# A change to a kernel

A Trainium2 kernel in raw Bass. Each change is traced through the code before it is run; then its result is given, and at the end why.

## The inputs

From the reference program:

~~~python
D_MODEL = 1024
BATCH = 1
SEQ = 256
DEPTH = 2
CONV_WIDTH = D_MODEL // 2
CONV_HEADS = 8
CONV_K = 3
POOL_WIDTH = D_MODEL // 2
POOL_WINDOWS = (2, 4, 8, 16)
POOL_GROUPS = len(POOL_WINDOWS)
POOL_GROUP_DIM = POOL_WIDTH // POOL_GROUPS
MIX_WIDTH = CONV_WIDTH + POOL_WIDTH
IN_COLS = 4 * CONV_WIDTH + 2 * POOL_WIDTH
NORM_EPS = 1e-6
N_MIXERS = 4
HEAD_DIM = 64
Q_BLOCK = 128
D_FF = 2816
EPS = 1e-6
NEG = -1e30
FORCE = 1e9
NSA_HQ = 16
NSA_HKV = 4
CMP_BLOCK = 32
CMP_STRIDE = 16
CMP_HIDDEN = 256
SEL_BLOCK = 64
SEL_TOPK = 16
NSA_WINDOW = 512
NSA_IN = NSA_HQ * HEAD_DIM + 6 * NSA_HKV * HEAD_DIM + 3 * NSA_HQ
DIFF_H = 8
DIFF_IN = 3 * DIFF_H * 2 * HEAD_DIM
GDN_H = 8
GDN_DK = 128
GDN_DV = 128
GDN_CONV = 4
GDN_CHUNK = 64
GDN_QKV = GDN_H * (2 * GDN_DK + GDN_DV)
GDN_IN = GDN_QKV + 2 * GDN_H + GDN_H * GDN_DV
SWA_HQ = 16
SWA_HKV = 4
SWA_WINDOW = 128
SWA_IN = (SWA_HQ + 2 * SWA_HKV) * HEAD_DIM
f32 = jnp.float32
_drawn_inputs = setup_inputs
def setup_inputs(seed=0):
    out = dict(first_inputs(seed))
    for name, value in second_inputs(seed + 1).items():
        if name != "x":
            out[name + "_2"] = value
    return out
def setup_inputs(seed=0):
    import zlib
    import numpy as np
    out = dict(_drawn_inputs(seed))
    spreads = {}
    factors = {'g_post': 2.785,
     'ffn1_norm_2': 5.364,
     'mix_norm_2': 3.338,
     'ffn2_norm_2': 6.351,
     'nsa_q_norm_2': 8.0,
     'nsa_k_norm_2': 8.0,
     'nsa_cmp_pos_2': 8.0,
     'diff_q_norm_2': 5.885,
     'diff_k_norm_2': 7.162,
     'diff_subln_2': 7.621}
    for name, (base, spread) in spreads.items():
        noise = np.random.default_rng([zlib.crc32(name.encode()), seed]).standard_normal(out[name].shape)
        drawn = base * np.exp(spread * noise) if base else spread * noise
        out[name] = __import__('jax').numpy.asarray(drawn.astype(out[name].dtype))
    for name, factor in factors.items():
        out[name] = (out[name] * factor).astype(out[name].dtype)
    return out
~~~

## The kernel

This version passes the check below. Parts that the changes do not touch are left out, as marked.

~~~python
import math
from contextlib import ExitStack
import concourse.bass as bass
from concourse import mybir
from concourse.alu_op_type import AluOpType as ALU
F32 = mybir.dt.float32
F32R = mybir.dt.float32r
I32 = mybir.dt.int32
ACT = mybir.ActivationFunctionType
AX = mybir.AxisListType
P = 128
T = 256
TT = T // P
D = 1024
KD = D // P
# ... lines 16 to 20 left out
DFF = 2816
NPAIR = DFF // 256
# ... lines 23 to 34 left out
SPL = 3
# ... lines 36 to 43 left out
OUT1_ORDER = [2, 3, 0, 1]
# ... lines 45 to 47 left out
CONV_NSA, CONV_NSA_O, CONV_DIFF, CONV_DIFF_O = 3, 4, 7, 8
OUT_BLK, OUT_NSA, OUT_DIFF = (0, 1), 3, 6
OUT_FFN = {0: 2, 1: 4, 2: 5, 3: 7}
class Tally:
    def __init__(self, sem):
        self.sem, self.n, self.it, self.per = sem, 0, None, 0
# ... lines 54 to 57 left out
    def value(self, n):
        return n if self.it is None else n + self.it * self.per
def stream_items():
# ... lines 61 to 68 left out
    for c in OUT1_ORDER:
        items.append(("w", "out1", 0, c))
        if c != OUT1_ORDER[0]:
# ... lines 72 to 78 left out
    items += [("w", "out1", 1, c) for c in OUT1_ORDER]
    def ffn(q):
        got = []
        for j in range(NPAIR):
# ... lines 83 to 85 left out
        return got + [("w", "fout", q, NPAIR - 1)]
# ... lines 87 to 89 left out
    items += [("w", "nsao", c) for c in range(4)]
    items += ffn(1) + ffn(2)
    items += [("w", "diff", c) for c in range(12)]
    items += [("w", "diffo", c) for c in range(4)]
    items += ffn(3)
    return items
def two_blocks_kernel(nc, a, out):
    ctx = ExitStack()
    with ctx:
# ... lines 99 to 102 left out
        x = sb("x", [P, TT, D])
        xn = sb("xn", [P, TT, D])
# ... lines 105 to 111 left out
        sT_hi = sb("sT_hi", [P, KD, T], F32R)
        sT_lo = sb("sT_lo", [P, KD, T], F32R)
# ... lines 114 to 116 left out
        bias_c = sb("bias_c", [P, TT, HQ, NCMP])
        dist = sb("dist", [P, T])
        dist_c = sb("dist_c", [P, TT, NCMP])
# ... lines 120 to 161 left out
        cmp_hi, cmp_lo = (v.rearrange("p k t -> p (k t)")[:, 0:1920]
                          .rearrange("p (k m n) -> p k m n", k=2, m=CMP_TILES) for v in (sT_hi, sT_lo))
        cmp_flat = [v.rearrange("p k t -> p (k t)") for v in (sT_hi, sT_lo)]
# ... lines 165 to 172 left out
        gates = sb("gates", [P, TT, NGATE])
# ... lines 174 to 179 left out
        wtmp = proj[:, TT * NSA_IN:TT * NSA_IN + 512]
        whi_f, hT_hi_f, sT_hi_f, cmp_hi_f = (v.bitcast(F32) for v in (whi[:, :, :], hT_hi[:, :, :], sT_hi[:, :, :], cmp_hi))
        acc = ctx.enter_context(nc.psum_tensor("acc", [P, 8, 512], F32))
# ... lines 183 to 192 left out
        chunk_used = sem("chunk_used")
# ... lines 194 to 197 left out
        mod_ps = sem("mod_ps")
        diag_ready = sem("diag_ready")
        gate_ps = sem("gate_ps")
        gate_sb = sem("gate_sb")
        x_ready = sem("x_ready")
        ss_ready = sem("ss_ready")
# ... lines 204 to 206 left out
        feat_ready = sem("feat_ready")
# ... lines 208 to 211 left out
        y_ps = sem("y_ps")
# ... lines 213 to 215 left out
        dve_step = sem("dve_step")
# ... lines 217 to 250 left out
        w_raw = [r for r, it in enumerate(items) if it[0] == "w"]
        w_at = {items[r][1:]: w for w, r in enumerate(w_raw)}
# ... lines 253 to 259 left out
        def source(item):
            if item[0] == "ada":
                return col_chunk(a["w_ada"][item[1]], item[2] * CC)
            kind, *at = item[1:]
            if kind == "in1":
                return col_chunk(a["w_in"][at[0]], at[1] * CC)
            if kind == "out1":
                return row_chunk(a["w_out"][at[0]], at[1])
            if kind == "fin":
                return col_chunk(ffn_in[at[0]], at[2] * DFF + at[1] * CC)
            if kind == "fout":
                return row_chunk(ffn_out[at[0]], at[1])
            if kind == "nsa":
                return col_chunk(a["nsa_w_in_2"][0], at[0] * CC, NGATE if at[0] == 10 else CC)
            if kind == "cmp":
                return a["nsa_cmp_w1_2"][0, at[0]].rearrange("(k p) n -> p k n", p=P)[:, at[1] * 8:at[1] * 8 + 8, :]
            if kind == "nsao":
                return row_chunk(a["nsa_w_out_2"][0], at[0])
            if kind == "diff":
# ... lines 279 to 285 left out
        out_last = [w_at[k] for k in (("out1", 0, 1), ("out1", 1, 1), ("fout", 0, 10), ("nsao", 3), ("fout", 1, 10),
                                      ("fout", 2, 10), ("diffo", 3), ("fout", 3, 10))]
        def bank_complete(eng, o, k):
            if k < 3:
                eng.wait_ge(y_ps, 3 * o + k + 1)
            else:
                eng.wait_ge(chunk_used, out_last[o] + 1)
        def pair_at(j):
            return 3 * j - 1 if j else 0
        def landed_value(r, it=0):
# ... lines 296 to 298 left out
        def _(sp):
# ... lines 300 to 323 left out
            while r < len(items):
                if items[r][1] == "fin":
                    ffn_loads(items[r][2], r)
                    r += 3 * NPAIR
# ... lines 328 to 332 left out
            for tt in range(TT):
                sp.wait_ge(x_ready, 2 * 7 + tt + 1)
                sp.dma_start(out[0].rearrange("(t p) n -> p t n", p=P)[:, tt], x[:, tt, :]).then_inc(out_stored, 16)
            sp.wait_ge(out_stored, 16 * TT)
        @block.gpsimd
        def _(pool):
# ... lines 339 to 375 left out
            step(nc.gpsimd.iota(dist_c[:, :, :], pattern=[[P, TT], [-16, NCMP]], base=-31, channel_multiplier=1,
                                allow_small_or_imprecise_dtypes=True))
            def pooling(l):
                p0 = pf[:, 16:20, :]
                src, dst = p0, pool_a
                for g, d in enumerate((1, 2, 4, 8)):
                    step(nc.gpsimd.tensor_copy(dst[:, g:4, 0:d], src[:, g:4, 0:d]))
                    step(nc.gpsimd.tensor_tensor(dst[:, g:4, d:T], src[:, g:4, d:T], src[:, g:4, 0:T - d], ALU.add))
                    src, dst = dst, (pool_b if dst is pool_a else pool_a)
                for g, w in enumerate(WINDOWS):
# ... lines 386 to 405 left out
            pool.wait_ge(x_ready, 4)
            for h in range(HQ):
# ... lines 408 to 412 left out
                step(nc.gpsimd.affine_select(out=bias_c[:, :, h, :], in_=bias_c[:, :, h, :], compare_op=ALU.is_ge,
                                             fill=NEG, base=-31, pattern=[[P, TT], [-16, NCMP]],
# ... lines 415 to 427 left out
            nc.gpsimd.affine_select(out=dist_c[:, :, :], in_=dist_c[:, :, :], compare_op=ALU.is_ge, fill=0.0,
                                    base=-31, pattern=[[P, TT], [-16, NCMP]],
                                    channel_multiplier=1).then_inc(bias_ready, 1)
        nsa_steps = [(b, hkv, tt) for b in ("sel", "win") for hkv in range(HKV) for tt in range(TT)]
        nsa_steps += [("cmp", half, tt) for half in range(2) for tt in range(TT)]
        diff_steps = [("diff", hp, tt) for hp in range(DIFF_H // 2) for tt in range(TT)]
        NS = len(nsa_steps)
        att_steps = nsa_steps + diff_steps
        NA = len(att_steps)
        pj = proj[:, 0:TT * NSA_IN].rearrange("p (t n) -> p t n", t=TT)
        vblk = pj[0:8 * NCMP, :, 1024:1536]
        pd = proj[:, :].rearrange("p (t n) -> p t n", t=TT)
# ... lines 440 to 443 left out
        def _(act):
# ... lines 445 to 449 left out
            def split_hi(w, it=0, n=CH):
                r = w_raw[w]
                act.wait_ge(raw_landed[r % RAW], landed_value(r, it))
                if w >= SPL:
                    act.wait_ge(chunk_used, it * 6 + (w - SPL + 1))
                nc.scalar.activation(whi[:, w % SPL, 0:n], raw[:, r % RAW, 0:n], ACT.Copy).then_inc(hi_ready, 1)
            def split_to(w):
# ... lines 457 to 464 stand in the diff
                    act.sem_inc(ss_ready, 1)
            def to_features(f, dst, scale=None, shift=None):
                for kt in range(KD):
                    if kt % 2 == 0:
                        act.wait_ge(turned, 4 * f + kt // 2 + 1)
                    src = acc[:, kt // 2, (kt % 2) * T:(kt % 2) * T + T]
                    if shift is not None:
                        nc.scalar.activation(h1[:, kt, :], src, ACT.Identity, bias=shift(kt), scale=scale(kt))\
                          .then_inc(feat_hi, 1)
                    elif scale is not None:
# ... lines 475 to 477 left out
            def ffn(q):
                w0 = w_at[("fin", q, 0, 0)]
                def silu_pair(j, it=0):
                    act.wait_ge(chunk_used, it * 6 + (w0 + pair_at(j) + 1))
                    act.wait_ge(gated, it * 2 + (NPAIR * q + j))
                    nc.scalar.activation(silu_a[:, j % 2, :], acc[:, (2 * j) % 4, :], ACT.Silu).then_inc(silu_ready, 1)
                for j in range(2):
                    split_to(w0 + pair_at(j) + LEAD)
                    silu_pair(j)
                split_to(w0 + 4 + LEAD)
# ... lines 488 to 493 left out
                split_to(w0 + 29 + LEAD)
                silu_pair(10)
                split_to(w0 + 31 + LEAD)
            def evict(n, w, dst, func=ACT.Copy, width=None):
                act.wait_ge(chunk_used, w + 1)
                src = acc[:, n % 4, :]
                if width is not None:
                    src = src.rearrange("p (t n) -> p t n", t=TT)[:, :, 0:width]
                nc.scalar.activation(dst, src, func).then_inc(proj_ready, 1)
            act.wait_ge(c_ps, 1)
            nc.scalar.activation(cact[:, :], acc[:, 7, 0:KD], ACT.Silu).then_inc(cact_ready, 1)
            nc.scalar.activation(lam_s[:, 7:8], acc[:, 7, 0:1], ACT.Copy).then_inc(silu_ready, 1)
            for l in range(2):
                if l == 0:
                    act.wait_ge(x_landed, 16)
                    for tt in range(TT):
# ... lines 510 to 517 stand in the diff
                for n, c in enumerate(IN1_ORDER):
                    w = w_at[("in1", l, c)]
                    split_to(w + LEAD)
                    func = ACT.Silu if c in (6, 7, 10, 11) else ACT.Copy
                    evict(n, w, proj[:, c * 512:(c + 1) * 512], func)
                act.wait_ge(gate_ps, l + 1)
                nc.scalar.activation(gate_row[:, :], acc[:, 4:6, :].rearrange("p b n -> p (b n)"), ACT.Copy)\
                  .then_inc(gate_sb, 1)
                for c in OUT1_ORDER[:3]:
                    split_to(w_at[("out1", l, c)] + LEAD)
                for tt in range(TT):
                    bank_complete(act, l, 2 * tt + 1)
                    step(nc.scalar.activation(scratch[:, tt * D:(tt + 1) * D],
# ... lines 531 to 540 stand in the diff
            def turn_out(n, dst, gain, who):
                for b in range(n):
                    yield b
            def attention(first, last):
                for i in range(first, last + 4):
                    if i >= first + 4 and att_steps[i - 4][0] == "diff":
                        j = i - 4
# ... lines 548 to 554 left out
                        if j >= NA - TT:
# ... lines 556 to 558 left out
                    if first + 2 <= i < last + 2:
# ... lines 560 to 562 left out
                        if j >= first + 2:
                            act.wait_ge(pv_ps, j - 1)
                        if s[0] == "cmp":
                            nc.scalar.activation(pT[0:8 * NCMP, j % 2, 0:P], acc[0:8 * NCMP, 4, 0:P], ACT.Copy)\
                              .then_inc(pT_act, 1)
                        else:
                            n = (4 if s[0] != "diff" else 2) * nk(s)
# ... lines 570 to 575 stand in the diff
                        b = i % 3
                        if s[0] == "cmp":
                            nc.scalar.activation(sc[:, b, 0:8 * NCMP], sc[:, b, 0:8 * NCMP], ACT.Exp)\
                              .then_inc(probs, 1)
                        else:
                            for m in range(4):
                                v = sc[:, b, m * nk(s):(m + 1) * nk(s)]
                                ins = nc.scalar.activation(v, v, ACT.Exp, bias=nmax[:, b, m:m + 1],
# ... lines 584 to 590 stand in the diff
                split_to(w + LEAD)
                if n in (8, 9):
                    tt = n - 8
                    act.wait_ge(proj_ready, 24 + 8)
                    act.wait_ge(cmpr_ready, 2)
                    if tt:
                        act.wait_ge(sq_free, 1)
# ... lines 598 to 601 left out
                if c in (4, 5):
                    act.wait_ge(chunk_used, w + 1)
                    for tt in range(TT):
# ... lines 605 to 620 left out
            split_to(w_at[("cmp", 0, 0)] + LEAD)
# ... lines 622 to 624 left out
            for kv in range(2):
                for half in range(2):
                    split_to(w_at[("cmp", kv, half)] + LEAD)
            for kv in range(2):
                act.wait_ge(chunk_used, w_at[("cmp", kv, 1)] + 1)
# ... lines 630 to 652 left out
            for e in range(2):
                half = slice(e * DH, (e + 1) * DH)
                nc.scalar.activation(kblk[half, :, e * NCMP:(e + 1) * NCMP],
                                     acc[half, 4, P:P + HKV * NCMP].rearrange("p (h n) -> p h n", h=HKV), ACT.Copy,
                                     scale=colB[half, B_NK:B_NK + 1]).then_inc(cmp_sb, 1)
            attention(0, NS)
            to_features(CONV_NSA_O, sT_hi)
            for c in range(3):
# ... lines 661 to 667 stand in the diff
                split_to(min(w + LEAD, w_at[("diff", 11)]))
                if n in (8, 9):
                    tt = n - 8
                    act.wait_ge(proj_ready, 35 + 8)
                    if tt:
                        act.wait_ge(sq_free, 2 + tt)
                    nc.scalar.activation(scratch[:, 0:2 * D], pd[:, tt, 0:2 * D], ACT.Square).then_inc(qsq_ready, 1)
# ... lines 675 to 683 left out
            attention(NS, NA)
            to_features(CONV_DIFF_O, sT_hi, scale=lambda kt: gsub[:, 0:1])
            for c in range(3):
                split_to(w_at[("diffo", c)] + LEAD)
            ffn_all(3)
        @block.vector
        def _(dve):
# ... lines 691 to 719 left out
            def stream_to(w):
                end = w_raw[min(w, NW - 1)] + 1
                while raw_at[0] < end:
                    r = raw_at[0]
                    if items[r][0] == "ada":
                        accumulate_ada(r, items[r][1], items[r][2])
                    else:
                        split_lo(r, size(items[r]), w_raw.index(r))
                    raw_at[0] += 1
# ... lines 729 to 740 left out
            def normalise(n_ss, tiles=range(TT)):
                for tt in tiles:
                    dve.wait_ge(ss_ready, n_ss + tt + 1)
                    rsqrt(rs[:, tt:tt + 1], stat[:, tt:tt + 1], 1, 1.0 / D)
                    nc.vector.tensor_scalar(xn[:, tt, :], x[:, tt, :], rs[:, tt:tt + 1], None, ALU.mult)\
                      .then_inc(xn_ready, 1)
            def to_features(f, dst_hi, dst_lo, scale=None):
                for kt in range(KD):
                    if kt % 2 == 0:
                        dve.wait_ge(feat_hi, 8 * f + kt + 2)
                    src = acc[:, kt // 2, (kt % 2) * T:(kt % 2) * T + T]
                    if scale is not None:
                        nc.vector.scalar_tensor_tensor(out=dst_lo[:, kt, :], in0=src, scalar=scale(kt),
                                                       in1=dst_hi[:, kt, :], op0=ALU.mult, op1=ALU.subtract)\
                          .then_inc(feat_ready, 1)
# ... lines 756 to 762 stand in the diff
                        xv = x[:, tt, nh * 512:(nh + 1) * 512]
                        ins = nc.vector.scalar_tensor_tensor(out=xv, in0=acc[:, 4 + 2 * tt + nh, :], scalar=factor,
                                                             in1=xv, op0=ALU.mult, op1=ALU.add)
# ... lines 766 to 772 stand in the diff
                    dve.wait_ge(silu_ready, it * 2 + (NPAIR * q + j + 2))
                    dve.wait_ge(chunk_used, it * 6 + (w0 + pair_at(j) + 2))
                    dve.wait_ge(s_ready, it * 2 + (8 + NPAIR * q + j))
                    nc.vector.tensor_tensor(sact[:, :], silu_a[:, j % 2, :], acc[:, (2 * j + 1) % 4, :],
                                            ALU.mult).then_inc(gated, 1)
                    dve.wait_ge(gated, it * 2 + (NPAIR * q + j + 2))
                    at = slice(2 * (j % 2), 2 * (j % 2) + 2)
                    sv = sact.rearrange("p (k t) -> p k t", t=T)
                    step(nc.vector.tensor_copy(sT_hi[:, at, :], sv))
                    nc.vector.tensor_tensor(sT_lo[:, at, :], sv, sT_hi_f[:, at, :], ALU.subtract).then_inc(s_ready, 1)
                for j in range(2):
                    stream_to(w0 + pair_at(j) + 1 + LEAD)
                    gate_pair(j)
                stream_to(w0 + 4 + LEAD)
# ... lines 787 to 796 left out
                stream_to(w0 + 30 + LEAD)
                gate_pair(10)
                stream_to(w0 + 31 + LEAD)
# ... lines 800 to 805 left out
            normalise(0, [0])
            ada_chunks(1)
            normalise(0, [1])
# ... lines 809 to 814 left out
            def modulation(l, part):
                dve.wait_ge(mod_ps, 2 * l + part + 1)
                if part == 0:
                    step(nc.vector.tensor_tensor(mod[:, 0:16], acc[:, 6 if l == 0 else 0, 0:16], colB[:, 24 * l:24 * l + 16], ALU.add))
                    step(nc.vector.tensor_copy(shift1[:, l, :], mod[:, 0:8]))
                    step(nc.vector.scalar_tensor_tensor(out=gain1[:, l, :], in0=mod[:, 8:16], scalar=1.0,
                                                        in1=colA[:, A_GPRE + 8 * l:A_GPRE + 8 * l + 8], op0=ALU.add,
                                                        op1=ALU.mult))
                    dve.sem_inc(diag_ready, 1)
                else:
                    step(nc.vector.tensor_tensor(mod[:, 16:24], acc[:, 4, 16:24],
                                                 colB[:, 24 * l + 16:24 * l + 24], ALU.add))
                    step(nc.vector.tensor_tensor(gate_col[:, :], mod[:, 16:24],
                                                 colA[:, A_GPOST + 8 * l:A_GPOST + 8 * l + 8], ALU.mult))
                    for kt in range(KD):
                        ins = nc.vector.tensor_scalar(diag[:, kt * P:(kt + 1) * P], ident[:, :],
                                                      gate_col[:, kt:kt + 1], None, ALU.mult)
                        step(ins)
                    dve.sem_inc(diag_ready, 2)
            def y_split(k0, n):
                for k in range(k0, k0 + n, 2):
                    step(nc.vector.tensor_copy(sT_hi[:, k:k + 2, :], y1[:, k:k + 2, :]))
                    nc.vector.tensor_tensor(sT_lo[:, k:k + 2, :], y1[:, k:k + 2, :], sT_hi_f[:, k:k + 2, :],
                                            ALU.subtract).then_inc(s_ready, 1)
            n_ss = 0
            x_updates = 0
            n_proj = 0
            for l in range(2):
                if l == 0:
# ... lines 844 to 852 stand in the diff
                    nc.vector.tensor_tensor(hT_lo[:, kt, :], h1[:, kt, :], hT_hi_f[:, kt, :], ALU.subtract)\
                      .then_inc(feat_ready, 1)
                for n, c in enumerate(IN1_ORDER):
                    stream_to(w_at[("in1", l, c)] + LEAD)
                    if n == 0 and l == 0:
                        dve.wait_ge(consts_ready, 1)
                        step(nc.vector.reciprocal(pos1[:, :], pos1[:, :]))
                        for g, w in enumerate(WINDOWS):
# ... lines 861 to 879 left out
                    if n == 6:
                        modulation(l, 1)
# ... lines 882 to 886 left out
                    dve.wait_ge(proj_ready, n_proj + 11 + hf)
                    step(nc.vector.tensor_tensor(y1[:, 2 * hf:2 * hf + 2, :], v1[:, 2 * hf:2 * hf + 2, :],
                                                 pf[:, 4 + 2 * hf:6 + 2 * hf, :], ALU.mult))
                    y_split(2 * hf, 2)
                n_proj += 12
                for c in OUT1_ORDER[:3]:
# ... lines 893 to 916 stand in the diff
                O = acc[:, 6 + j % 2, :]
                if s[0] == "cmp":
                    half, tt = s[1:]
                    step(nc.vector.reciprocal(rw[:, 0:8], psums[:, j % 4, 0:8]))
                    step(nc.vector.tensor_tensor(
                        rw[:, 0:8], rw[:, 0:8],
# ... lines 923 to 931 left out
                tt, nh, h0 = s[2], 4, 4 * s[1]
                ps = psums[:, j % 4, 0:nh]
                gv = gates[:, tt, 3 * h0:3 * (h0 + nh)].rearrange("p (h e b) -> p e h b", e=2, b=3)[:, :, :, br]
                step(nc.vector.reciprocal(rw[:, 0:nh], ps))
                rv = rw[:, 0:nh].rearrange("p (e h) -> p e h", e=2)
                step(nc.vector.tensor_tensor(rv, rv, gv, ALU.mult))
                ov = xn[:, tt, h0 * DH:(h0 + nh) * DH].rearrange("p (h e d) -> p e h d", e=2, d=DH)
# ... lines 939 to 945 left out
                else:
                    step(ins)
                    nc.vector.tensor_tensor(ov, ov, wtmp[:, 0:nh * DH].rearrange("p (e h d) -> p e h d", e=2, d=DH),
                                            ALU.add).then_inc(combined, 1)
                dve.wait_ge(combined, j + 1)
            def attention(first, last):
                for i in range(first, last + (4 if first == 0 else 1)):
                    if i >= first + 4 and first == 0:
                        combine(i - 4)
                    if i < last:
# ... lines 956 to 988 left out
                    if first < i <= last:
# ... lines 990 to 999 left out
                        elif s[0] == "diff":
# ... lines 1001 to 1005 left out
                                                                scalar=lam_s[:, 5:6], in1=ps[:, 0:2], op0=ALU.mult,
                                                                op1=ALU.mult))
                            for h in range(2):
                                ins = nc.vector.scalar_tensor_tensor(out=pv[:, h, :], in0=pv[:, 2 + h, :],
                                                                     scalar=ps[:, 8 + h:9 + h], in1=pv[:, h, :],
                                                                     op0=ALU.mult, op1=ALU.add)
# ... lines 1012 to 1019 stand in the diff
                if n == 4:
                    for kv in range(2):
                        for hb in range(2):
                            dve.wait_ge(kc_ps, 2 * kv + hb + 1)
                            step(nc.vector.tensor_copy(
                                kcT[DH:P, kv, 2 * hb:2 * hb + 2, 0:T - 1],
# ... lines 1026 to 1047 left out
                if n == 10:
                    for tt in range(TT):
# ... lines 1050 to 1059 left out
            stream_to(w_at[("cmp", 0, 0)] + LEAD)
# ... lines 1061 to 1064 left out
            stream_to(w_at[("cmp", 0, 1)] + LEAD)
            stream_to(w_at[("cmp", 1, 0)] + LEAD)
            stream_to(w_at[("cmp", 1, 1)] + LEAD)
# ... lines 1068 to 1089 left out
                    acc[0:8 * NCMP, 7, f * DH:(f + 1) * DH].unsqueeze(1).to_broadcast(shape),
                    vmask[:, :].unsqueeze(2).to_broadcast(shape), ALU.mult).then_inc(vblk_ready, 1)
            dve.wait_ge(bias_ready, 1)
            attention(0, NS)
            for tt in range(TT):
                dve.sem_inc(xn_ready, 1)
# ... lines 1096 to 1107 stand in the diff
                stream_to(w_at[("diff", min(n + LEAD, 11))])
                if n in (8, 9):
                    tt = n - 8
                    dve.wait_ge(qsq_ready, 4 + tt + 1)
                    step(nc.vector.tensor_reduce(out=stat[:, 32 * tt:32 * tt + 32],
                                                 in_=scratch[:, 0:2 * D].rearrange("p (g d) -> p g d", d=DH),
                                                 axis=AX.X, op=ALU.add))
# ... lines 1115 to 1117 left out
                for tt in range(TT if n == 10 else 0):
# ... lines 1119 to 1121 left out
            for b in (5, 7, 1, 3):
                dve.wait_ge(qk_turned, 8 + DIFF_BANKS.index(b) + 1)
                dst = (qT if b < 4 else kT)[:, 2 * (b % 4):2 * (b % 4) + 2, :]
                gcol = gq[:, 1:2] if b < 4 else colB[:, B_DK:B_DK + 1]
                nc.vector.tensor_scalar(dst, acc[:, b, :].rearrange("p (h t) -> p h t", h=2), gcol, None,
                                        ALU.mult).then_inc(qk_dve, 1)
            dve.wait_ge(gexp_ready, 3)
# ... lines 1129 to 1134 stand in the diff
                                             in_=scratch[:, tt * D:(tt + 1) * D].rearrange("p (g d) -> p g d", d=P),
                                             axis=AX.X, op=ALU.add))
                rsqrt(rs[:, 8 * tt:8 * tt + 8], stat[:, 8 * tt:8 * tt + 8], 8, 1.0 / P)
                ov = xn[:, tt, :].rearrange("p (h d) -> p h d", d=P)
                ro = rs[:, 8 * tt:8 * tt + 8].unsqueeze(2).to_broadcast([P, DIFF_H, P])
                nc.vector.tensor_tensor(ov, ov, ro, ALU.mult).then_inc(xn_ready, 1)
# ... lines 1141 to 1147 stand in the diff
            def turn(f):
                for tt in range(TT):
                    pe.wait_ge(xn_ready, 2 * f + tt + 1)
                    for kt in range(KD):
                        ins = nc.tensor.transpose(acc[:, kt // 2, (kt % 2) * T + tt * P:(kt % 2) * T + tt * P + P],
                                                  xn[:, tt, kt * P:(kt + 1) * P], ident[:, :])
                        if tt == 1 and kt % 2 == 1:
                            ins.then_inc(turned, 1)
            def chunk_ready(w, it=0):
                pe.wait_ge(raw_done, it * 6 + (w_raw[w] + 1))
            def cols_by_tokens(w, bank, it=0, first=None):
                s = w % SPL
                hi = whi[:, s, :].rearrange("p (k n) -> p k n", k=8)
                lo = wlo[:, s, :].rearrange("p (k n) -> p k n", k=8)
                for ft in range(2):
                    o = acc[:, bank, ft * T:(ft + 1) * T]
                    cs = slice(ft * P, (ft + 1) * P)
                    for kt in range(KD):
                        if first is not None and ft == 0 and kt % 2 == 0:
                            pe.wait_ge(feat_ready, 8 * first + kt + 2)
                        nc.tensor.matmul(o, hi[:, kt, cs], hT_hi[:, kt, :], start=kt == 0, stop=False)
                        nc.tensor.matmul(o, hi[:, kt, cs], hT_lo[:, kt, :], start=False, stop=False)
                        ins = nc.tensor.matmul(o, lo[:, kt, cs], hT_hi[:, kt, :], start=False, stop=kt == KD - 1)
                ins.then_inc(chunk_used, 1)
            def tokens_by_cols(w, bank, n=CC, first=None):
                s = w % SPL
                hi = whi[:, s, 0:8 * n].rearrange("p (k n) -> p k n", k=8)
                lo = wlo[:, s, 0:8 * n].rearrange("p (k n) -> p k n", k=8)
                for tt in range(TT):
                    o = acc[:, bank, tt * T:tt * T + n]
                    ts = slice(tt * P, (tt + 1) * P)
                    for kt in range(KD):
                        if first is not None and tt == 0 and kt % 2 == 0:
                            pe.wait_ge(feat_ready, 8 * first + kt + 2)
                        nc.tensor.matmul(o, hT_hi[:, kt, ts], hi[:, kt, :], start=kt == 0, stop=False)
# ... lines 1183 to 1205 stand in the diff
            pe.wait_ge(params_landed, 16 * N_PARAMS)
            nc.tensor.transpose(acc[:, 4, 0:A_N], rowsA[0:A_N, :], ident[0:A_N, 0:A_N])
            nc.tensor.transpose(acc[:, 5, 0:B_N], rowsB[0:B_N, :], ident[0:B_N, 0:B_N]).then_inc(cols_ready, 1)
            def sum_modulation(l, part):
                pe.wait_ge(ada_ready, 2 * l + part)
                b = 4 if part else 0
                for j in (range(0, 16) if part == 0 else range(16, 24)):
# ... lines 1213 to 1216 left out
                pe.wait_ge(raw_done, r + 1)
                for j in (2 * r, 2 * r + 1):
                    ins = nc.tensor.matmul(acc[:, 6, j:j + 1], acc_ada[:, j * P:(j + 1) * P], ones[:, 0:1],
                                           start=True, stop=True)
                if r == 4:
                    turn(0)
            ins.then_inc(mod_ps, 1)
# ... lines 1224 to 1229 stand in the diff
                    chunk_ready(w)
                    if n >= 4:
                        pe.wait_ge(proj_ready, n_proj + n - 3)
                    cols_by_tokens(w, n % 4, first=l if n == 0 else None)
                    if n == 6:
                        pe.wait_ge(wsmall_landed, 48)
# ... lines 1236 to 1241 left out
                        sum_modulation(l, 1)
                    if n == 10:
                        pe.wait_ge(diag_ready, 3 * (l + 1) if l == 0 else 6)
                        for nh in range(2):
                            ins = nc.tensor.matmul(acc[:, 4 + nh, :], ones[:, :], diag[:, nh * 512:(nh + 1) * 512],
                                                   start=True, stop=True)
# ... lines 1248 to 1258 stand in the diff
            def ffn(q, n_s):
                f = CONV_FFN[q]
                turn(f)
                w0 = w_at[("fin", q, 0, 0)]
                def in_chunk(j, half, it=0):
                    w = w0 + pair_at(j) + half
# ... lines 1265 to 1275 stand in the diff
                    if j:
                        down(0)
                with pe.Fori(0, 4) as it:
                    for j in (2, 3):
                        in_chunk(j, 0, it)
                        in_chunk(j, 1, it)
# ... lines 1282 to 1289 stand in the diff
                n = nk(s)
                if s[0] == "cmp":
                    pe.wait_ge(cmp_sb, 3)
                    for p4 in range(4):
                        pair = 4 * s[1] + p4
                        ins = nc.tensor.matmul(acc[:, b, p4 * 2 * n:(p4 + 1) * 2 * n],
# ... lines 1296 to 1351 left out
            def attention(first, last):
                n_mixed = 0 if first == 0 else 4
                for i in range(first, last + 3):
                    if i < last:
# ... lines 1356 to 1358 left out
                    if first + 2 <= i < last + 2:
# ... lines 1360 to 1375 left out
            n_s += NPAIR
            turn(CONV_NSA)
            for n, c in enumerate(NSA_ORDER):
                w = w_at[("nsa", c)]
                chunk_ready(w)
# ... lines 1381 to 1383 left out
                if n == 3:
                    for kv in range(2):
                        pe.wait_ge(proj_ready, n_proj + kv + 1)
                        for h in range(HKV):
                            for tt in range(TT):
# ... lines 1389 to 1396 left out
            for kv in range(2):
                for half in range(2):
                    w = w_at[("cmp", kv, half)]
                    chunk_ready(w)
                    hi = whi[:, w % SPL, :].rearrange("p (k n) -> p k n", k=8)
                    lo = wlo[:, w % SPL, :].rearrange("p (k n) -> p k n", k=8)
                    o = acc[:, 4 + kv, 0:CMP_HIDDEN]
                    for k in range(8):
# ... lines 1405 to 1407 left out
                        nc.tensor.matmul(o, bh, hi[:, k, :], start=m == 0, stop=False)
                        nc.tensor.matmul(o, bh, lo[:, k, :], start=False, stop=False)
                        ins = nc.tensor.matmul(o, bl, hi[:, k, :], start=False, stop=m == 15)
                    ins.then_inc(chunk_used, 1)
# ... lines 1412 to 1416 left out
            for pair in range(8):
                for tt in range(TT):
# ... lines 1419 to 1421 left out
            def turn_keys(b):
                for h in range(HKV):
# ... lines 1424 to 1426 left out
                    for tt in range(TT):
# ... lines 1428 to 1450 left out
                                       stop=True)
            ins.then_inc(vsel_ps, 1)
            pe.wait_ge(kcn_ready, 2)
            nc.tensor.transpose(acc[:, 4, P:P + rows], kcn.rearrange("p c d -> p (c d)"), ident[0:rows, 0:rows])\
              .then_inc(kcn_ps, 1)
            pe.wait_ge(qk_act, 4)
# ... lines 1457 to 1467 stand in the diff
            n_s += NPAIR
            turn(CONV_DIFF)
            for n in range(12):
                w = w_at[("diff", n)]
                chunk_ready(w)
                if n >= 4:
# ... lines 1474 to 1477 left out
            for bank in DIFF_BANKS:
                if bank < 4:
                    pe.wait_ge(proj_ready, n_proj - 3 + bank)
                for pair in (2 * bank, 2 * bank + 1):
                    for tt in range(TT):
                        ins = turn_heads(pd[:, tt, pair * P:(pair + 1) * P], bank, pair, tt)
                ins.then_inc(qk_turned, 1)
            pe.wait_ge(qk_act, 8)
# ... lines 1486 to 1496 stand in the diff
         "ffn1_norm_2", "ffn1_w_in_2", "ffn1_w_out_2", "mix_norm_2", "ffn2_norm_2", "ffn2_w_in_2", "ffn2_w_out_2",
         "nsa_w_in_2", "nsa_w_out_2", "nsa_q_norm_2", "nsa_k_norm_2", "nsa_cmp_pos_2", "nsa_cmp_w1_2",
         "nsa_cmp_w2_2", "diff_w_in_2", "diff_w_out_2", "diff_q_norm_2", "diff_k_norm_2", "diff_lambda_2",
         "diff_subln_2"]
def kernel(**inputs):
    import numpy as _np
# ... lines 1503 to 1507 left out
    for name in _USED:
        arr = _np.ascontiguousarray(inputs[name])
        arrays[f"in_{name}_dram"] = arr
        args[name] = nc.dram_tensor(f"in_{name}_dram", arr.shape, _mybir.dt.from_np(arr.dtype),
                                    kind="ExternalInput").ap()
    out = nc.dram_tensor("out_dram", (1, T, D), F32, kind="ExternalOutput").ap()
# ... lines 1514 to 1516 left out
~~~

## The check

Each version is built for the chip and then run in the instruction-level simulator with its race detector on. The run must end, and the outputs must be finite and agree with the reference within bounds. A version can fail by a data race, a semaphore race, a deadlock, NaN or inf, wrong values, a read of memory that it has not written, or a refusal by the build. The simulator fills memory that was never written with NaN and refuses most reads of bytes that still belong to an earlier tile.

## Change 1, to the kernel above

~~~diff
--- before.py
+++ after.py
@@ -457,8 +457,8 @@
                 while split_at[0] <= min(w, NW - 1):
                     split_hi(split_at[0], n=size(items[w_raw[split_at[0]]]))
                     split_at[0] += 1
-            def sumsq(n_x, n_ss):
-                for tt in range(TT):
+            def sumsq(n_x, tiles=range(TT)):
+                for tt in tiles:
                     act.wait_ge(x_ready, 2 * n_x + tt + 1)
                     step(nc.scalar.activation(scratch[:, tt * D:(tt + 1) * D], x[:, tt, :], ACT.Square,
                                               accum_out=stat[:, tt:tt + 1]))
@@ -510,8 +510,6 @@
                         step(nc.scalar.activation(scratch[:, tt * D:(tt + 1) * D], x[:, tt, :], ACT.Square,
                                                   accum_out=stat[:, tt:tt + 1]))
                         act.sem_inc(ss_ready, 1)
-                else:
-                    sumsq(1 - 1, None)
                 split_to(w_at[("in1", l, IN1_ORDER[0])])
                 act.wait_ge(diag_ready, 1 if l == 0 else 4)
                 to_features(l, hT_hi, scale=lambda kt: gain1[:, l, kt:kt + 1], shift=lambda kt: shift1[:, l, kt:kt + 1])
@@ -531,10 +529,12 @@
                                               acc[:, 4 + 2 * tt:6 + 2 * tt, :].rearrange("p b n -> p (b n)"),
                                               ACT.Square, accum_out=stat[:, 2 + tt:3 + tt]))
                     act.sem_inc(ss_ready, 1)
+                    sumsq(l, [tt])
             ffn_x = {0: 1, 1: 3, 2: 4, 3: 6}
             gain_of = {0: A_F1, 1: A_F2, 2: A_F1 + KD, 3: A_F2 + KD}
             def ffn_all(q):
-                sumsq(ffn_x[q], None)
+                if q:
+                    sumsq(ffn_x[q])
                 g0 = gain_of[q]
                 to_features(CONV_FFN[q], hT_hi, scale=lambda kt: colA[:, g0 + kt:g0 + kt + 1])
                 ffn(q)
@@ -570,6 +570,8 @@
                             nc.scalar.activation(pT[:, j % 2, 0:n],
                                                  acc[:, 4:6, :].rearrange("p b n -> p (b n)")[:, 0:n],
                                                  ACT.Copy).then_inc(pT_act, 1)
+                            if i >= NA:
+                                split_to(w_at[("diffo", i - NA)])
                     if i < last:
                         s = att_steps[i]
                         act.wait_ge(scored, i + 1)
@@ -584,7 +586,7 @@
                                                            accum_out=psums[:, i % 4, m:m + 1])
                             ins.then_inc(probs, 1)
             ffn_all(0)
-            sumsq(2, None)
+            sumsq(2)
             to_features(CONV_NSA, hT_hi, scale=lambda kt: colA[:, A_MIX + kt:A_MIX + kt + 1])
             for n, c in enumerate(NSA_ORDER):
                 w = w_at[("nsa", c)]
@@ -661,7 +663,7 @@
                 split_to(w_at[("nsao", c)] + LEAD)
             ffn_all(1)
             ffn_all(2)
-            sumsq(5, None)
+            sumsq(5)
             to_features(CONV_DIFF, hT_hi, scale=lambda kt: colA[:, A_MIX + KD + kt:A_MIX + KD + kt + 1])
             for n in range(12):
                 w = w_at[("diff", n)]
@@ -756,7 +758,7 @@
                     else:
                         nc.vector.tensor_tensor(dst_lo[:, kt, :], src, dst_hi[:, kt, :], ALU.subtract)\
                           .then_inc(feat_ready, 1)
-            def residual(o, factor):
+            def residual(o, factor, n_ss=None):
                 for tt in range(TT):
                     for nh in range(2):
                         bank_complete(dve, o, 2 * tt + nh)
@@ -766,7 +768,9 @@
                         if nh == 0:
                             step(ins)
                     ins.then_inc(x_ready, 1)
-                dve.wait_ge(x_ready, 2 * (o + 1))
+                    dve.wait_ge(x_ready, 2 * o + tt + 1)
+                    if n_ss is not None:
+                        normalise(n_ss, [tt])
             def ffn(q):
                 w0, r0 = w_at[("fin", q, 0, 0)], w_raw[w_at[("fin", q, 0, 0)]]
                 def gate_pair(j, it=0):
@@ -844,9 +848,8 @@
                     ada_chunks(3)
                     modulation(0, 0)
                     stream_to(0)
-                else:
-                    normalise(n_ss)
-                n_ss += 2
+                if l == 0:
+                    n_ss += 2
                 for kt in range(KD):
                     dve.wait_ge(feat_hi, 8 * l + kt + 1)
                     step(nc.vector.tensor_copy(hT_hi[:, kt, :], h1[:, kt, :]))
@@ -893,24 +896,24 @@
                     stream_to(w_at[("out1", l, c)] + LEAD)
                 dve.wait_ge(gate_sb, l + 1)
                 for tt in range(TT):
-                    dve.wait_ge(ss_ready, n_ss + tt + 1)
+                    dve.wait_ge(ss_ready, n_ss + 1)
                     step(nc.vector.tensor_tensor(
                         xn[:, tt, :], acc[:, 4 + 2 * tt:6 + 2 * tt, :].rearrange("p b n -> p (b n)"),
                         gate_row[:, :], ALU.mult))
                     rsqrt(rs[:, 2 + tt:3 + tt], stat[:, 2 + tt:3 + tt], 1, 1.0 / D)
                     nc.vector.scalar_tensor_tensor(out=x[:, tt, :], in0=xn[:, tt, :], scalar=rs[:, 2 + tt:3 + tt],
                                                    in1=x[:, tt, :], op0=ALU.mult, op1=ALU.add).then_inc(x_ready, 1)
-                n_ss += 2
-                dve.wait_ge(x_ready, 2 * (l + 1))
-                if l == 0:
-                    modulation(1, 0)
+                    dve.wait_ge(x_ready, 2 * l + tt + 1)
+                    if l == 0 and tt == 1:
+                        modulation(1, 0)
+                    normalise(n_ss + 1 - tt, [tt])
+                    n_ss += 2
             gain_of = {0: A_F1, 1: A_F2, 2: A_F1 + KD, 3: A_F2 + KD}
             def ffn_all(q, n_ss):
-                normalise(n_ss)
                 g0 = gain_of[q]
                 to_features(CONV_FFN[q], hT_hi_f, hT_lo, scale=lambda kt: colA[:, g0 + kt:g0 + kt + 1])
                 ffn(q)
-                residual(OUT_FFN[q], 0.5)
+                residual(OUT_FFN[q], 0.5, n_ss if q < 3 else None)
             def combine(j):
                 s = att_steps[j]
                 dve.wait_ge(pv_ps, j + 1)
@@ -1012,8 +1015,6 @@
                             ins.then_inc(mixed, 1)
             ffn_all(0, n_ss)
             n_ss += 2
-            normalise(n_ss)
-            n_ss += 2
             to_features(CONV_NSA, hT_hi_f, hT_lo, scale=lambda kt: colA[:, A_MIX + kt:A_MIX + kt + 1])
             for n, c in enumerate(NSA_ORDER):
                 stream_to(w_at[("nsa", c)] + LEAD)
@@ -1096,12 +1097,11 @@
             to_features(CONV_NSA_O, sT_hi_f, sT_lo)
             for c in range(3):
                 stream_to(w_at[("nsao", c)] + LEAD)
-            residual(OUT_NSA, 1.0)
+            residual(OUT_NSA, 1.0, n_ss)
+            n_ss += 2
             ffn_all(1, n_ss)
             n_ss += 2
             ffn_all(2, n_ss)
-            n_ss += 2
-            normalise(n_ss)
             n_ss += 2
             to_features(CONV_DIFF, hT_hi_f, hT_lo, scale=lambda kt: colA[:, A_MIX + KD + kt:A_MIX + KD + kt + 1])
             for n in range(12):
@@ -1129,6 +1129,7 @@
             step(nc.vector.tensor_tensor(lam_s[:, 4:5], lam_s[:, 3:4], lam_s[:, 2:3], ALU.subtract))
             step(nc.vector.tensor_scalar(lam_s[:, 5:6], lam_s[:, 4:5], LAM_INIT, None, ALU.subtract))
             attention(NS, NA)
+            stream_to(w_at[("diffo", 1)])
             for tt in range(TT):
                 dve.wait_ge(osq_ready, tt + 1)
                 step(nc.vector.tensor_reduce(out=stat[:, 8 * tt:8 * tt + 8],
@@ -1141,7 +1142,8 @@
             to_features(CONV_DIFF_O, sT_hi_f, sT_lo, scale=lambda kt: gsub[:, 0:1])
             for c in range(3):
                 stream_to(w_at[("diffo", c)] + LEAD)
-            residual(OUT_DIFF, 1.0)
+            residual(OUT_DIFF, 1.0, n_ss)
+            n_ss += 2
             ffn_all(3, n_ss)
         @block.tensor
         def _(pe):
@@ -1183,23 +1185,32 @@
                         nc.tensor.matmul(o, hT_hi[:, kt, ts], lo[:, kt, :], start=False, stop=False)
                         ins = nc.tensor.matmul(o, hT_lo[:, kt, ts], hi[:, kt, :], start=False, stop=kt == KD - 1)
                 ins.then_inc(chunk_used, 1)
-            def out_chunk(w, kts, start, stop):
+            def out_tile(w, kts, tt, start=False, last=False):
                 s = w % SPL
                 hi = whi[:, s, :].rearrange("p (k n) -> p k n", k=2)
                 lo = wlo[:, s, :].rearrange("p (k n) -> p k n", k=2)
+                ts = slice(tt * P, (tt + 1) * P)
+                for nh in range(2):
+                    o = acc[:, 4 + 2 * tt + nh, :]
+                    ns = slice(nh * 512, (nh + 1) * 512)
+                    for k in range(2):
+                        sh, sl = sT_hi[:, kts[k], ts], sT_lo[:, kts[k], ts]
+                        nc.tensor.matmul(o, sh, hi[:, k, ns], start=start and k == 0, stop=False)
+                        nc.tensor.matmul(o, sh, lo[:, k, ns], start=False, stop=False)
+                        ins = nc.tensor.matmul(o, sl, hi[:, k, ns], start=False, stop=last and k == 1)
+                    if last and tt + nh < 2:
+                        ins.then_inc(y_ps, 1)
+                if tt == TT - 1:
+                    ins.then_inc(chunk_used, 1)
+            def out_chunk(w, kts, start):
                 for tt in range(TT):
-                    ts = slice(tt * P, (tt + 1) * P)
-                    for nh in range(2):
-                        o = acc[:, 4 + 2 * tt + nh, :]
-                        ns = slice(nh * 512, (nh + 1) * 512)
-                        for k in range(2):
-                            sh, sl = sT_hi[:, kts[k], ts], sT_lo[:, kts[k], ts]
-                            nc.tensor.matmul(o, sh, hi[:, k, ns], start=start and k == 0, stop=False)
-                            nc.tensor.matmul(o, sh, lo[:, k, ns], start=False, stop=False)
-                            ins = nc.tensor.matmul(o, sl, hi[:, k, ns], start=False, stop=stop and k == 1)
-                        if stop and tt + nh < 2:
-                            ins.then_inc(y_ps, 1)
-                ins.then_inc(chunk_used, 1)
+                    out_tile(w, kts, tt, start=start)
+            def out_last_two(w, kts, wait_for_last):
+                for tt in range(TT):
+                    out_tile(w, kts[0], tt)
+                    if tt == 0:
+                        wait_for_last()
+                    out_tile(w + 1, kts[1], tt, last=True)
             pe.wait_ge(consts_ready, 2)
             pe.wait_ge(c_landed, 16)
             nc.tensor.transpose(acc[:, 7, 0:KD], rowsC[:, :], ident[0:KD, 0:KD]).then_inc(c_ps, 1)
@@ -1224,6 +1235,7 @@
             n_s = n_proj = 0
             for l in range(2):
                 if l:
+                    pe.wait_ge(diag_ready, 4)
                     turn(l)
                 for n, c in enumerate(IN1_ORDER):
                     w = w_at[("in1", l, c)]
@@ -1248,11 +1260,15 @@
                         ins.then_inc(gate_ps, 1)
                 n_proj += 12
                 pe.wait_ge(gate_sb, l + 1)
-                for n, c in enumerate(OUT1_ORDER):
-                    w = w_at[("out1", l, c)]
-                    chunk_ready(w)
+                def ready(n):
+                    chunk_ready(w_at[("out1", l, OUT1_ORDER[n])])
                     pe.wait_ge(s_ready, n_s + n + 1)
-                    out_chunk(w, [2 * c, 2 * c + 1], n == 0, n == 3)
+                kts = [[2 * c, 2 * c + 1] for c in OUT1_ORDER]
+                for n in range(2):
+                    ready(n)
+                    out_chunk(w_at[("out1", l, OUT1_ORDER[n])], kts[n], n == 0)
+                ready(2)
+                out_last_two(w_at[("out1", l, OUT1_ORDER[2])], kts[2:], lambda: ready(3))
                 n_s += 4
                 if l == 0:
                     sum_modulation(1, 0)
@@ -1265,11 +1281,15 @@
                     chunk_ready(w, it)
                     pe.wait_ge(gated if half else silu_ready, it * 2 + (NPAIR * q + j))
                     cols_by_tokens(w, (2 * j + half) % 4, first=f if j + half == 0 else None)
-                def down(j, it=0):
+                def down_ready(j, it=0):
                     w = w0 + 3 * j + 4 if j < NPAIR - 1 else w0 + 32
                     chunk_ready(w, it)
                     pe.wait_ge(s_ready, it * 2 + (n_s + j + 1))
-                    out_chunk(w, [2 * (j % 2), 2 * (j % 2) + 1], j == 0, j == NPAIR - 1)
+                    return w
+                def pair_tiles(j):
+                    return [2 * (j % 2), 2 * (j % 2) + 1]
+                def down(j, it=0):
+                    out_chunk(down_ready(j, it), pair_tiles(j), j == 0)
                 for j in range(2):
                     in_chunk(j, 0)
                     in_chunk(j, 1)
@@ -1282,8 +1302,16 @@
                         down(j - 1, it)
                 in_chunk(10, 0)
                 in_chunk(10, 1)
-                down(9)
-                down(10)
+                out_last_two(down_ready(9), [pair_tiles(9), pair_tiles(10)], lambda: down_ready(10))
+            def attention_out(kind, f):
+                def ready(n):
+                    chunk_ready(w_at[(kind, n)])
+                    pe.wait_ge(feat_ready, 8 * f + 2 * n + 2)
+                for n in range(2):
+                    ready(n)
+                    out_chunk(w_at[(kind, n)], [2 * n, 2 * n + 1], n == 0)
+                ready(2)
+                out_last_two(w_at[(kind, 2)], [[4, 5], [6, 7]], lambda: ready(3))
             def scores(i):
                 s = att_steps[i]
                 b = 2 * (i % 2)
@@ -1457,11 +1485,7 @@
             pe.wait_ge(qk_dve, 4)
             attention(0, NS)
             turn(CONV_NSA_O)
-            for n in range(4):
-                w = w_at[("nsao", n)]
-                chunk_ready(w)
-                pe.wait_ge(feat_ready, 8 * CONV_NSA_O + 2 * n + 2)
-                out_chunk(w, [2 * n, 2 * n + 1], n == 0, n == 3)
+            attention_out("nsao", CONV_NSA_O)
             ffn(1, n_s)
             n_s += NPAIR
             ffn(2, n_s)
@@ -1486,11 +1510,7 @@
             pe.wait_ge(qk_dve, 8)
             attention(NS, NA)
             turn(CONV_DIFF_O)
-            for n in range(4):
-                w = w_at[("diffo", n)]
-                chunk_ready(w)
-                pe.wait_ge(feat_ready, 8 * CONV_DIFF_O + 2 * n + 2)
-                out_chunk(w, [2 * n, 2 * n + 1], n == 0, n == 3)
+            attention_out("diffo", CONV_DIFF_O)
             ffn(3, n_s)
 N_PARAMS = 18
 _USED = ["x", "c", "w_ada", "b_ada", "g_pre", "w_in", "w_conv", "w_pool", "pool_scale", "w_out", "g_post",
~~~

### Trace

1. Hunks in order.
- ACT `sumsq` takes a tile list.
- The `sumsq` at the head of l=1 is removed, and `sumsq(l, [tt])` follows each y square. `ffn_all(0)` drops its own.
- ACT attention gains `split_to(w_at[("diffo", i - NA)])`, touching `whi` and `hi_ready`.
- DVE `residual` normalises per tile; `normalise` leaves the l=1 head, `ffn_all` and the NSA/DIFF entries.
- The DVE out1 tail updates x, runs `modulation(1, 0)` at tt=1 and normalises per tile.
- DVE gains `stream_to(w_at[("diffo", 1)])`.
- PE `out_chunk` becomes `out_tile`, with `out_last_two` on banks 4-7, `y_ps` and `chunk_used`.
- PE gains `pe.wait_ge(diag_ready, 4)`; `down` and `attention_out` are reshaped.

2. Does `ss_ready` mean the same thing on both sides? ACT gives 1, 2 at the start. For l=0 it gives y0=3, x0=4, y1=5, x1=6. DVE has `n_ss`=2.
At tt=0 it waits 3, then `normalise(n_ss + 1 - tt, [tt])` waits 3+0+1=4, and `n_ss` becomes 4. At tt=1 it waits 5, then `normalise(4, [1])` waits 4+1+1=6. `n_ss`=6.
For l=1, `if l == 0` skips the extra 2, so the waits are 7, 8, 9, 10 against y0, x0, y1, x1. `n_ss`=10.
`ffn_all(0, 10)` ends in `residual(2, 0.5, 10)`, which waits 11 and 12; ACT `sumsq(2)` produces these. NSA residual: 13, 14 from `sumsq(3)`. ffn 1: 15, 16 from `sumsq(4)`. ffn 2: 17, 18 from `sumsq(5)`. DIFF residual: 19, 20 from `sumsq(6)`. ffn 3 passes None. Every count meets its producer.

3. Do `x_ready` waits match? Updates give 1,2 (l=0), 3,4 (l=1), then `2*o+tt+1`: 5,6 for o=2 up to 15,16 for o=7. ACT `sumsq(l,[tt])` waits 2l+tt+1; `sumsq(2)` waits 5,6. SP waits 15, 16. These agree.

4. Can ACT and DVE lock in the out1 tail? ACT squares y0, increments 3, then waits x_ready 2l+1. DVE needs only 3 and `gate_sb` to update x0. ACT then gives 4 and DVE normalises tile 0. ACT waits for bank 7 through `chunk_used`, which PE reaches without any DVE action after y0: the fourth chunk's sT and split come from earlier DVE work (`OUT1_ORDER[:3]` plus LEAD, `y_split`). LEAD's value is left out; before the change, too, the fourth chunk's split had to come from this loop before the tail waited for `chunk_used`. No cycle appears.

5. Is the early `turn(1)` safe on bank 0? `modulation(1, 0)` reads `acc[:, 0, 0:16]`, and tile 0's `xn_ready` now precedes that read. `diag_ready` goes 1 (part 0), 3 (part 1, +2), 4 after `modulation(1, 0)`, whose reading instruction is a `step`. `pe.wait_ge(diag_ready, 4)` stands before `turn(l)`. PE has already issued `sum_modulation(1, 0)` by then, so DVE's `mod_ps` 3 can arrive. The collision and the deadlock are both excluded.

6. Other early turns of tile 0 write banks 0-3 while DVE or ACT still read banks 6-7. Are readers of banks 0-3 finished?
Before `turn(2)`, `ready(3)` waits s_ready 4 of that block, after DVE waited proj_ready `n_proj + 11 + hf`, i.e. 12 at the end, so all evictions are done. After an ffn, `down_ready(10)` waits the eleventh s_ready, after gate pair 10 read its bank. After attention, `feat_ready` 8f+8 follows both feature readers.
Banks 4-7 are next written after `turn`, whose tt=1 wait needs tile 1 normalised, hence all residual reads issued before it and their results awaited through `x_ready`. Banks, not addresses, must be kept apart, as the Trainium skill's PSUM page says; they are.

7. Does `out_last_two` keep sums and signals? For out1, order [2,3,0,1]: chunks 2 and 3 use `out_chunk`, with start only at n=0. Then tile 0 takes c=0 and c=1, and tile 1 likewise. `w_raw` counts only "w" items, so the ada items between do not break `w + 1`. ffn uses w0+31 with tiles 2,3 and w0+32 with tiles 0,1; before, `down(9)` and `down(10)` used these.
`y_ps` fires only under `last` at (0,0), (0,1), (1,0): three per output, each after its bank's final matmul. Bank 7 is covered by `chunk_used`. In tile 1, chunk w increments first and w+1 second, so the count order stands. TensorE completes matmuls in program order, by the Trainium skill's TensorE page, so these increments are sound. Four banks each hold one group; none restarts another.

8. Can delaying chunk w's `chunk_used` behind readiness of w+1 deadlock? The split of w+1 needs chunk w-2 used (`w - SPL + 1`). At an ffn end, w0+32 needs 30 chunks of that ffn, complete before `silu_pair(10)` passes. In Fori, `down` still fires after tt=1. No cycle.

9. xn, x, rs and stat. In out1, xn[tt] is scratch, then x[tt] is updated, `x_ready` is awaited, and only then does normalise overwrite xn[tt]. This closes both the x read and the xn overwrite. Tile columns of rs and stat differ (tt against 2+tt). Earlier PE reads of xn ended before the chunks that fed this output. ACT reads x tile 0 while DVE writes tile 1: disjoint. Next writes of x[0] come after `ss_ready` was awaited.

10. The early diffo split. In the second attention i runs to NA+3, and the branch `first + 2 <= i < last + 2` reaches i=NA and NA+1, giving diffo 0 and 1; in the first attention i stays below NS+2, under NA=NS+8. The split of diffo 1 needs diff 10 used, which is long done. DVE `stream_to(diffo 1)` follows its last mixing, so ACT can reach i=NA+1 on PE work alone. The splits write `whi` and `wlo`. Whether these share bytes with attention buffers is in left-out lines; the earlier clamp to diff 11 leaves that question open, and the printed lines show no alias.

11. For l=1, ACT `to_features` still waits diag_ready 4 and `turned`. `ffn_all(0)` features wait `turned`, which needs both normalised tiles. No new operand form appears: the matmul shapes and engines are those of the removed code.

12. The riskiest printed access is the turn over bank 0 against the modulation read, closed by `pe.wait_ge(diag_ready, 4)`. The residual doubt is the unprinted memory map around the diffo splits. The forecast is a pass.

Verdict before the run: it passes the check (chance of passing: 82 in 100).

### Result

The version passed the check.

## Why change 1 passed

A near version failed with a data race:

~~~text
PsumBankConflict: PSUM bank conflict (core 0): DVE READ(acc) and the earlier PE WRITE(acc) both use PSUM bank 0, partitions 0-31, and nothing orders them: the earlier instruction is PE instruction #739 and engine DVE is only synchronized with PE instructions through #737.
Prior Instruction I-5280 :  PE Matmult out=[dt.float32@acc_set+256:[[4096, 128], [1, 128]]] in=[dt.float32@ident_set:[[128, 128], [1, 128]], dt.float32@xn_set+128:[[2048, 128], [1, 128]]] start_tensor_calc=True stop_tensor_calc=True is_transpose=True tile_size=(128, 128) tile_position=(0, 0) 
[cut]
~~~

From that version to this one:

~~~diff
--- before.py
+++ after.py
@@ -905,8 +905,8 @@
                                                    in1=x[:, tt, :], op0=ALU.mult, op1=ALU.add).then_inc(x_ready, 1)
                     dve.wait_ge(x_ready, 2 * l + tt + 1)
+                    if l == 0 and tt == 1:
+                        modulation(1, 0)
                     normalise(n_ss + 1 - tt, [tt])
                     n_ss += 2
-                if l == 0:
-                    modulation(1, 0)
             gain_of = {0: A_F1, 1: A_F2, 2: A_F1 + KD, 3: A_F2 + KD}
             def ffn_all(q, n_ss):
@@ -1236,4 +1236,5 @@
             for l in range(2):
                 if l:
+                    pe.wait_ge(diag_ready, 4)
                     turn(l)
                 for n, c in enumerate(IN1_ORDER):
~~~

The easiest place to break is bank 0 at the start of block 1. `normalise(n_ss + 1 - tt, [tt])` now raises `xn_ready` for tile 0 before DVE reaches `modulation(1, 0)`, which reads `acc[:, 6 if l == 0 else 0, 0:16]`, that is bank 0. `turn(l)` waits only for `xn_ready` before its tile 0 transposes write `acc[:, kt // 2, ...]` from bank 0 on.

`pe.wait_ge(diag_ready, 4)` closes this. `diag_ready` is 1 and then 3 from block 0, and reaches 4 only after `modulation(1, 0)`, whose bank read is a `step`. In the kernel before the change `modulation(1, 0)` preceded `normalise(n_ss)` of both tiles in DVE order.

The near version lacks the wait and calls `modulation(1, 0)` after the tile loop. Its message names a PE transpose at `acc_set+256` from `xn_set+128`: kt = 1, tile 0, bank 0. After tile 0's signal, DVE's remaining reads of `acc` in block 0 are tile 1's, of banks 6 and 7, and that of `modulation(1, 0)`, of bank 0, so the DVE read in the message is `modulation`'s. Moving the call before tile 1's `normalise` still leaves tile 0's signal earlier, so the wait is the sufficient line.

The rule, that two engines may not touch one bank and quadrant unordered, comes from the message and the PSUM page of the Trainium skill, which reports `PSUM_COLLISION` on trn2. The near version on a chip: not run.

The trace in hindsight. The forecast was right, and step 5 decided it for the right cause: the turn over bank 0 held back by `diag_ready` 4. The recounts in steps 2, 3, 7, 8 and 10 hold.

Step 6 is false in one number: "`n_proj + 11 + hf`, i.e. 12 at the end". The turn discussed follows block 1, where `n_proj` is 12, so the last wait is 12 + 11 + 1 = 24. The conclusion stands.

Step 9 is also wrong where it says that "ACT reads x tile 0 while DVE writes tile 1". Wherever ACT squares x, `normalise` of tile 0 waits for the `ss_ready` of that square before DVE writes tile 1, so the two are in order as well as disjoint.

Step 4 rested on the left-out value of LEAD, and step 10 on the left-out memory map around the diffo splits. The pass settles both doubts for the simulator, not for a chip.

To carry over. When a change signals one tile earlier so that TensorE can start on it, list every PSUM bank its first writes touch, and check that each other-engine read of those banks is ordered before them by a wait, not by its place after the signal.
